# A change to a kernel

A Trainium2 kernel in raw Bass. Each change is traced through the code before it is run; then its result is given, and at the end why.

## The inputs

From the reference program:

~~~python
D_MODEL = 1024
BATCH = 1
SEQ = 1024
DEPTH = 2
DEC_BATCH = 8
DEC_SEQ = 8
PAST_LEN = 8192
PAGE_SIZE = 128
GLA_HEADS = 4
GLA_DK = 32
GLA_DV = 64
GLA_WIDTH = GLA_HEADS * GLA_DV
GLA_LOWRANK = 16
GLA_GATE_TAU = 16.0
GLA_CHUNK = 32
LRU_WIDTH = 256
LRU_BLOCKS = 4
LRU_BLOCK_W = LRU_WIDTH // LRU_BLOCKS
CONV_WIDTH = 4
LRU_C = 8.0
MLA_HEADS = 8
MLA_NOPE = 64
MLA_ROPE = 32
MLA_V = 64
MLA_WIDTH = MLA_HEADS * MLA_V
MLA_Q_LORA = 256
MLA_KV_LORA = 128
ROPE_THETA = 10000.0
ATTN_Q_BLOCK = 128
MIX_WIDTH = GLA_WIDTH + LRU_WIDTH + MLA_WIDTH
D_FF = -(-8 * D_MODEL // (3 * 256)) * 256
DEEPNORM_ALPHA = (2.0 * DEPTH) ** 0.25
DEEPNORM_BETA = (8.0 * DEPTH) ** -0.25
IN_SIZES = (GLA_HEADS * GLA_DK, GLA_HEADS * GLA_DK, GLA_WIDTH, GLA_WIDTH, GLA_LOWRANK,
            LRU_WIDTH, LRU_WIDTH, MLA_Q_LORA, MLA_KV_LORA, MLA_ROPE)
IN_COLS = sum(IN_SIZES)
kernel_name = 'hybrid_gla_rglru_mla_deepnorm_adaln_step'
~~~

The reference program's inputs, by name, type and shape:

~~~text
x_prompt: float32 [1, 1024, 1024]
x_sample: float32 [8, 8, 1024]
c_prompt: float32 [1, 1024]
c_sample: float32 [8, 1024]
state_gla: float32 [2, 8, 4, 32, 64]
state_lru: float32 [2, 8, 256]
state_conv: float32 [2, 8, 3, 256]
cache_ckv: float32 [2, 640, 128, 128]
cache_krope: float32 [2, 640, 128, 32]
page_table: int32 [8, 64]
ln_in_g: float32 [1024]
ln_in_b: float32 [1024]
w_ada: float32 [2, 1024, 6144]
b_ada: float32 [2, 6144]
w_in: float32 [2, 1024, 1712]
gla_w_gate: float32 [2, 16, 128]
gla_b_gate: float32 [2, 128]
gla_norm_g: float32 [2, 64]
lru_conv_w: float32 [2, 4, 256]
lru_conv_b: float32 [2, 256]
lru_w_a: float32 [2, 4, 64, 64]
lru_b_a: float32 [2, 256]
lru_w_x: float32 [2, 4, 64, 64]
lru_b_x: float32 [2, 256]
lru_lambda: float32 [2, 256]
mla_q_norm_g: float32 [2, 256]
mla_w_uq: float32 [2, 256, 8, 96]
mla_kv_norm_g: float32 [2, 128]
mla_w_uk: float32 [2, 128, 8, 64]
mla_w_uv: float32 [2, 128, 8, 64]
w_out: float32 [2, 1024, 1024]
ln1_g: float32 [2, 1024]
ln1_b: float32 [2, 1024]
ffn_w_gu: float32 [2, 1024, 5632]
ffn_w_down: float32 [2, 2816, 1024]
ln2_g: float32 [2, 1024]
ln2_b: float32 [2, 1024]
~~~

## The kernel

This version passes the check below. Parts that the changes do not touch are left out, as marked.

~~~python
from contextlib import ExitStack
import numpy as np
import concourse.bass as bass
from concourse import mybir
F32 = mybir.dt.float32
BF16 = mybir.dt.bfloat16
F32R = mybir.dt.float32r
I32 = mybir.dt.int32
ALU = mybir.AluOpType
ACT = mybir.ActivationFunctionType
AX = mybir.AxisListType
P = 128
D = 1024
KD = D // P
DEPTH = 2
assert DEPTH == 2
TP = 1024
SB, ST = 8, 8
# ... lines 19 to 43 left out
CB = LOWRANK + QL + L + ROPE
# ... lines 45 to 47 left out
M_SH1, M_SC1, M_G1, M_SH2, M_SC2, M_G2 = 0, 8, 16, 24, 32, 40
# ... lines 49 to 92 left out
def build(nc, a, out, n_phys):
    ctx = ExitStack()
    with ctx:
# ... lines 96 to 101 left out
        HT = at("hT", o_ht, [P, KD, T])
# ... lines 103 to 108 left out
        ADA = at("adaT", o, [P, 48, 9]); o += up(48 * 36)
        PRM = at("params", o, [P, Q_N]); o += up(Q_N * 4)
        EPS = at("eps", o, [P, 2]); o += up(32)
# ... lines 112 to 117 left out
        RS = at("ln_rstd", o, [P, 2, 1]); o += up(32)
# ... lines 119 to 138 left out
        def bank(i, n=1):
            return PSUM[:, i:i + n, :].rearrange("p b x -> p (b x)")
# ... lines 141 to 144 left out
        def sem(name):
            s = held[-1].enter_context(nc.semaphore(name))
            taken.append(s.num)
            return s
# ... lines 149 to 172 left out
        def bc(ap, n):
            return ap.unsqueeze(len(ap.shape)).to_broadcast(list(ap.shape) + [n])
# ... lines 175 to 186 left out
        def row_norm(name, y_row, g_row, b_row, added, yc):
# ... lines 188 to 206 left out
            def root(act, blk):
                n = rows(LT_ORDER[blk])
                act.wait_ge(st, blk + 1)
                act.activation(SD[0:n, blk % 2, 0:1], MV[0:n, blk % 2, 1:2], ACT.Sqrt, bias=EPS[0:n, 0:1]).then_inc(sq, 1)
            def finish(dve, lk, blk):
                n = rows(LT_ORDER[blk])
                dve.wait_ge(st, blk + 1)
                dve.scalar_tensor_tensor(y_row(blk)[0:n], halves(ln_psum(blk)[0:n]), MV[0:n, blk % 2, 0:1],
                                         halves(g_row[0:n]), ALU.subtract, ALU.mult).then_inc(nm, 1)
# ... lines 216 to 218 left out
                dve.scalar_tensor_tensor(y_row(blk)[0:n], y_row(blk)[0:n], RS[0:n, blk % 2, :], halves(b_row[0:n]),
                                         ALU.mult, ALU.add).then_inc(yc, 1)
# ... lines 221 to 223 left out
        def group_norm(name, zr, g_col, b_col, sh, sc, added, rows_at, back_psum):
            tr, st, sq, rs, nm = (sem(name + x) for x in ("_rows_in_psum", "_mean_var", "_std", "_rstd", "_row_done"))
            tb, ea, ed, xd, pm = (sem(name + x) for x in (
# ... lines 227 to 246 left out
            def back(pe, g, c):
# ... lines 248 to 252 left out
                if c == 4 and g == 2 and late:
                    pe.wait_ge(ea, 8)
                    pe.wait_ge(ed, 8)
# ... lines 256 to 266 left out
            def scale(dve, lk, blk):
# ... lines 268 to 274 left out
            def root(act, blk):
                n = rows(order[blk])
                act.wait_ge(st, blk + 1)
                act.activation(SD[0:n, blk % 2, 0:1], MV[0:n, blk % 2, 1:2], ACT.Sqrt, bias=EPS[0:n, 0:1]).then_inc(sq, 1)
            def norm(act, blk):
# ... lines 280 to 283 left out
                act.activation(zr(blk)[0:n], halves(ln_psum(blk)[0:n]), ACT.Identity, bias=SD[0:n, blk % 2, 1:2],
                               scale=RS[0:n, blk % 2, :]).then_inc(nm, 1)
            def affine(eng, o, i, k, b):
                if eng is nc.scalar:
                    return eng.activation(o, i, ACT.Identity, bias=b, scale=k)
                return eng.tensor_scalar(o, i, k, b, ALU.mult, ALU.add)
# ... lines 290 to 296 left out
            def modulate(eng, par, g, t0, t1, one=None):
                eng.wait_ge(tb, KD * (g + 1))
                eng.wait_ge(xt[par], 4 * g + 4)
                for k in range(par, KD, 2) if one is None else (par + 2 * one,):
                    affine(eng, HT[:, k, t0:t1], XT[:, k, t0:t1], ADA[:, sc + k, 0:1],
                           ADA[:, sh + k, 0:1]).then_inc(md[par], 1)
# ... lines 303 to 305 left out
            def samples(dve):
                hs = HT[:, :, TP:T].rearrange("p c (b t) -> p c b t", b=SB)
                xs = XT[:, :, TP:T].rearrange("p c (b t) -> p c b t", b=SB)
                dve.wait_ge(ea, 4 * with_samples + 4)
                dve.wait_ge(ed, 4 * with_samples + 4)
                dve.tensor_tensor(hs, xs, bc(ADA[:, sc:sc + KD, 1:9], ST), ALU.mult).then_inc(pm, 1)
                dve.wait_ge(pm, 1)
                dve.tensor_tensor(hs, hs, bc(ADA[:, sh:sh + KD, 1:9], ST), ALU.add).then_inc(md[1], 1)
            def kept(eng, g):
                eng.wait_ge(ea, 4 * g + 4)
                eng.wait_ge(ed, 4 * g + 4)
            def rows_read(pe, blk):
                pe.wait_ge(nm, blk + 1)
            def backs_read(pe, g, c):
                pe.wait_ge(ea, 4 * g + c // 2 + 1)
                pe.wait_ge(ed, 4 * g + c // 2 + 1)
            return turn, back, stats, scale, root, norm, keep, modulate, params, samples, kept, rows_read, backs_read, md
        def modulate_prompt(eng, c, sh, sc):
            i, o = XT[:, c, 0:TP], HT[:, c, 0:TP]
            s, b = ADA[:, sc + c, 0:1], ADA[:, sh + c, 0:1]
            if eng is nc.scalar or c % 2 == 0:
                eng.activation(o, i, ACT.Identity, bias=b, scale=s)
            else:
                eng.tensor_scalar(o, i, s, b, ALU.mult, ALU.add)
        def modulate_samples(eng, done, sh, sc):
            for c in range(KD):
                hs = HT[:, c, TP:T].rearrange("p (b t) -> p b t", b=SB)
                xs = XT[:, c, TP:T].rearrange("p (b t) -> p b t", b=SB)
                eng.tensor_tensor(hs, xs, bc(ADA[:, sc + c, 1:9], ST), ALU.mult).then_inc(done, 1)
            eng.wait_ge(done, KD)
            for c in range(KD):
                hs = HT[:, c, TP:T].rearrange("p (b t) -> p b t", b=SB)
                eng.tensor_tensor(hs, hs, bc(ADA[:, sh + c, 1:9], ST), ALU.add).then_inc(done, 1)
        def residual(eng, lk, done, tmp, ps, c, span, gate):
            t0, w = span
            wp = min(t0 + w, TP) - t0
            ins = eng.scalar_tensor_tensor(XT[:, c, t0:t0 + wp], ps[:, 0:wp], ADA[:, gate + c, 0:1],
                                           XT[:, c, t0:t0 + wp], ALU.mult, ALU.add)
            if wp < w:
                tmp = tmp[:, c % 2, :]
                lk(eng.tensor_tensor(tmp.rearrange("p (b t) -> p b t", b=SB),
                                     ps[:, wp:w].rearrange("p (b t) -> p b t", b=SB),
                                     bc(ADA[:, gate + c, 1:9], ST), ALU.mult))
                ins = eng.tensor_tensor(XT[:, c, TP:T], XT[:, c, TP:T], tmp, ALU.add)
# ... lines 350 to 355 left out
        def ada_vectors(eng, done, ps, m_0, m_1):
            eng.tensor_tensor(ADA[:, m_0:m_1], ps[:, m_0 * 9:m_1 * 9].rearrange("p (m n) -> p m n", n=9),
                              bc(PRM[:, Q_ADA + m_0:Q_ADA + m_1], 9), ALU.add).then_inc(done, 1)
            eng.wait_ge(done, 1)
            for m in (M_SC1, M_SC2):
                if not m_0 <= m < m_1:
                    continue
                eng.tensor_scalar(ADA[:, m:m + 8, :], ADA[:, m:m + 8, :], 1.0, 1.0 / ALPHA, ALU.add,
                                  ALU.mult).then_inc(done, 1)
        def of(name, at=None):
            v = a[name] if name in a else out[name]
            names = "abcdefg"[:len(v.shape) - 1]
            return v[bass.ds(layer[0] if at is None else at, 1)].rearrange(f"o {' '.join(names)} -> (o {names[0]}) {' '.join(names[1:])}")
        layer = [None]
        NA1 = 4
        AV1 = at("ada_rows_first", o_ht + 6 * T * 4, [P, NA1, 512])
        o = max(r1 + up(NBLK * D * 4), o_tokb)
        WADA = at("w_ada_first", o, [P, NA1, 4, KD, P]); o += NA1 * 4 * KD * P * 4
        assert o <= end and NA1 * 512 <= 2 * T
# ... lines 375 to 411 left out
        HIN, HIL = at("h_in_hi", o_hi, [P, KD, T]), at("h_in_lo", o_ht, [P, KD, T])
# ... lines 413 to 417 left out
        WBH0 = at("w_in_B_hi_0", o_bh, [P, KB0, CB])
        o_b = o_bh + up(KB0 * CB * 4)
        WBR, WBL = at("w_in_B", o_tokb - KD * CB * 4, [P, KD, CB]), at("w_in_B_lo", o_tokb - KD * CB * 4, [P, KD, CB])
# ... lines 421 to 463 left out
        def stage_in():
# ... lines 465 to 480 left out
                return 1 if kind == "W" else (i + n if kind == "T" else i) % 2
            rank = [sum(reader(x) == reader(g) for x in range(g + 1)) for g in range(len(items))]
            B_END, A_END = NBLK, at_item[("A", NBLK - 1, 0)] + 1
# ... lines 484 to 489 stand in the diff
                "in_h_rounded", "in_h_rest", "w_B_rounded", "w_B_rest", "w_A_rounded", "w_A_rest", "w_T_rounded", "w_T_rest"))
            s_xs, s_wg, s_li, s_out, s_g1, s_z, s_st, s_cv = (sem(x) for x in (
                "residual_stored", "gate_weights_in", "lru_weights_in", "lru_stored", "glrT_ones", "gv_gg_zeroed",
# ... lines 493 to 496 left out
            def wbh(k):
                return WBH0[:, k, :] if k < KB0 else WBH1[:, k - KB0, :]
# ... lines 499 to 504 left out
            with nc.Block() as block:
                @block.sync
                def _(sp):
                    sp.dma_start(WAR, of("w_in_A")).then_inc(s_wa, 16)
                    if layer[0] == 0:
                        sp.dma_start(CST[:, P:C_SEL], a["consts"][:, P:C_SEL]).then_inc(s_rest, 16)
                    sp.dma_start(PRM[:, 0:Q_ADA + M_G1], of("params")[:, 0:Q_ADA + M_G1]).then_inc(s_p, 16)
                    sp.dma_start(PRM[:, Q_ADA + M_G1:Q_ADA + 48],
                                 of("params", ada_row(M_G1))[:, Q_ADA + M_G1:Q_ADA + 48]).then_inc(s_p, 16)
                    sp.dma_start(PRM[:, Q_ADA + 48:Q_N], of("params")[:, Q_ADA + 48:Q_N]).then_inc(s_p, 16)
                    sp.dma_start(XKEPT, XT.rearrange("p k t -> p (k t)")).then_inc(s_xs, 16)
                    sp.wait_ge(s_xs, 16)
                    sp.dma_start(WG[0:LOWRANK], of("gla_w_gate")).then_inc(s_wg, 16)
                    sp.dma_start(WG[LOWRANK:LOWRANK + 1], of("gla_b_gate")).then_inc(s_wg, 16)
                    sp.dma_start(CVS, of("conv_state")).then_inc(s_li, 16)
                    sp.dma_start(WLRU, of("w_lru")).then_inc(s_li, 16)
                    sp.dma_start(H0, of("lru_state")).then_inc(s_li, 16)
                    sp.dma_start(GN, of("gla_norm_g").partition_broadcast(P)).then_inc(s_li, 16)
                    for j in range(NT):
# ... lines 524 to 530 left out
                        sp.dma_start(WTR[j % 3], of("w_in_T")[:, :, i * P:i * P + P]).then_inc(s_wt[j % 3], 16)
                        if j == 0:
                            sp.dma_start(GK, of("mla_kv_norm_g").partition_broadcast(P)).then_inc(s_mg, 16)
                            sp.dma_start(GQ, of("mla_q_norm_g").partition_broadcast(P)).then_inc(s_mg, 16)
                    sp.wait_ge(s_cv, 1)
                    sp.dma_start(of("conv_out"), CVO).then_inc(s_out, 16)
# ... lines 537 to 539 left out
                    sp.dma_start(of("lru_out"), HN).then_inc(s_out, 16)
# ... lines 541 to 546 left out
                def _(pe):
                    def part(g, k):
                        kind, i, n = items[g]
                        first, last = k == 0, k == KD - 1
                        if kind == "T":
                            t0, w = GROUPS[n]
                            return three_passes(pe, bank(g % 8)[:, 0:w], WTH[i % 3][:, k, :], WTL[i % 3][:, k, :],
                                                HIN[:, k, t0:t0 + w], HIL[:, k, t0:t0 + w], first, last)
                        r, t0 = rows(i), i * P
                        wh, wl, w = (WAH[:, k, :], WAL[:, k, :], CA) if kind == "A" else (wbh(k), WBL[:, k, :], CB)
                        return three_passes(pe, bank(g % 8)[0:r, 0:w], HIN[:, k, t0:t0 + r], HIL[:, k, t0:t0 + r],
# ... lines 558 to 576 left out
                        return ins
                    def lru_gate(g, c, k):
                        w, (t0, n) = k // 3, GROUPS[k % 3]
                        pe.wait_ge(s_li, 64)
# ... lines 581 to 588 stand in the diff
                                ins.then_inc(s_mm, 1)
                    for g in range(8, len(items)):
                        kind, i, n = items[g]
                        was_read(pe, g - 8)
# ... lines 593 to 606 left out
                def read(eng, par, g):
                    def put(o, i, scale=None):
                        if scale is not None and par == 0:
                            return eng.mul(o, i, scale)
                        if scale is not None:
                            return eng.tensor_scalar(o, i, scale, None, ALU.mult)
# ... lines 613 to 620 left out
                    else:
# ... lines 622 to 628 left out
                        else:
                            ins = put(LXP[:, i - 2, 3 + t0:3 + t0 + wp], ps[:, 0:wp])
                            if wp < w:
                                ins = put(LXS[:, i - 2, :, 3:3 + ST],
# ... lines 633 to 635 left out
                def _(act):
# ... lines 637 to 640 left out
                    def latent_squares():
# ... lines 642 to 651 left out
                        act.activation(RQ[:, 0], RQ[:, 0], ACT.Sqrt, scale=1.0 / QL, bias=EPS[:, 1:2]).then_inc(s_mr, 1)
# ... lines 653 to 658 left out
                    def log_gates():
# ... lines 660 to 668 left out
                        for x, (b0, b1) in enumerate(GCHUNKS):
                            n, w = gate_rows(x)
                            v = gx[0:n, b0 * P:b0 * P + w]
                            ins = act.activation(v, v, ACT.Exp, scale=-1.0)
                        lk(ins)
                        for x, (b0, b1) in enumerate(GCHUNKS):
                            n, w = gate_rows(x)
                            v = gx[0:n, b0 * P:b0 * P + w]
                            act.activation(v, v, ACT.Ln, bias=1.0).then_inc(s_a, 1)
                        act.activation(SPL[:, 1, :], SPL[:, 0, :], ACT.Ln, bias=1.0).then_inc(s_sp, 1)
# ... lines 679 to 683 left out
                    def sigmoid(g, c, k):
# ... lines 685 to 689 left out
                        act.activation(dst[:, t0:t0 + n], bank(g % 8)[:, 0:n], ACT.Sigmoid,
                                       bias=PRM[:, b + c:b + c + 1]).then_inc(s_ev[0], 1)
                    def recurrence():
                        act.wait_ge(s_cv, 1)
                        for c in range(2):
                            act.wait_ge(s_l, c + 1)
                            act.activation(LA[:, c], LR[:, c], ACT.Exp, scale=-1.0).then_inc(s_la, 1)
# ... lines 697 to 700 left out
                        for c in range(2):
                            act.wait_ge(s_ix, c + 1)
                            act.activation(LV[c], LR[:, c], ACT.Ln, bias=1.0).then_inc(s_ln, 1)
                        for c in range(2):
                            act.wait_ge(s_ln, c + 1)
                            act.activation(LV[c], LV[c], ACT.Exp, scale=-1.0).then_inc(s_lv, 1)
# ... lines 707 to 710 left out
                    def gelu(g, i, n):
                        t0, w = GROUPS[n]
                        act.wait_ge(s_mn, 1)
# ... lines 714 to 720 stand in the diff
                    for k in range(KD):
                        act.copy(WAH[:, k].bitcast(F32R), WAR[:, k]).then_inc(s_ah, 1)
                    for g, (kind, i, n) in enumerate(items):
# ... lines 724 to 747 left out
                def _(dve):
                    def split(j):
                        dve.wait_ge(s_th, j + 1)
                        dve.tensor_tensor(WTL[j % 3].bitcast(F32R), WTR[j % 3], WTH[j % 3],
                                          ALU.subtract).then_inc(s_tl, 1)
                    def kr_rope():
# ... lines 754 to 764 left out
                        dve.tensor_tensor(k1, k1, KRS[:, 0], ALU.subtract)
# ... lines 766 to 777 left out
                    def gate_kept(g, x):
# ... lines 779 to 782 left out
                        dve.scalar_tensor_tensor(gb[0:n, b0 * P:b0 * P + w], bank(g % 8)[0:n, 0:w], 0.0,
                                                 gx[0:n, b0 * P:b0 * P + w], ALU.min, ALU.subtract).then_inc(s_ev[1], 1)
                    def softplus():
                        dve.wait_ge(s_sp, 1)
                        lk(dve.tensor_scalar(SP8, PRM[:, Q_LAM:Q_LAM + 2], -1.0, 0.0, ALU.mult, ALU.max))
                        lk(dve.tensor_tensor(SP8, SP8, SPL[:, 1, :], ALU.add))
                        lk(dve.tensor_scalar(SP8, SP8, LRU_C, None, ALU.mult))
                    def conv(c):
# ... lines 791 to 794 left out
                        for sample in (False, True):
                            y, ys = XC[:, c, 0:TP], XC[:, c, TP:T].rearrange("p (b t) -> p b t", b=SB)
                            for kk in range(4):
                                w = PRM[:, Q_CW + 4 * c + kk:Q_CW + 4 * c + kk + 1]
                                x, xs = LXP[:, c, kk:kk + TP], LXS[:, c, :, kk:kk + ST]
                                o_, i_ = (ys, xs) if sample else (y, x)
                                if kk == 0:
                                    lk(dve.tensor_scalar(o_, i_, w, PRM[:, Q_CB + c:Q_CB + c + 1], ALU.mult, ALU.add))
                                else:
                                    ins = dve.scalar_tensor_tensor(o_, i_, w, o_, ALU.mult, ALU.add)
# ... lines 805 to 814 left out
                    def scan(c):
# ... lines 816 to 822 left out
                        lk(dve.tensor_tensor(us, us, H0[:, c, :], ALU.add))
                        lk(dve.memset(as_, 0.0))
                        dve.tensor_tensor_scan(XC[:, c], an, u, 0.0, ALU.mult, ALU.add).then_inc(s_h, 1)
                        dve.wait_ge(s_h, c + 1)
                        dve.tensor_copy(HN[:, c, 0:1], XC[:, c, TP - 1:TP])
                        ins = dve.tensor_copy(HN[:, c, 1:9], XC[:, c, TP:T].rearrange(
                            "p (b t) -> p b t", b=SB)[:, :, ST - 1])
# ... lines 830 to 839 stand in the diff
                        dve.tensor_tensor(WAL[:, k].bitcast(F32R), WAR[:, k], WAH[:, k], ALU.subtract).then_inc(s_al, 1)
                    for g, (kind, i, n) in enumerate(items):
                        if (kind, i) == ("A", 6):
# ... lines 843 to 847 left out
                        if (kind, i) == ("A", 3):
                            if layer[0] == 0:
# ... lines 850 to 867 left out
                    for b in range(SB if layer[0] == 0 else 0):
                        dve.tensor_scalar(IDX[:, b, 0:NCH], bc(PT[:, b], NCH), float(2 * NCH), None, ALU.mult)
                        lk(dve.tensor_scalar(IDX[:, b, NCH:NCH + 1], PT[:, b:b + 1], 2.0, None, ALU.mult))
                        lk(dve.tensor_tensor(IDX[:, b, :], IDX[:, b, :], IBASE, ALU.add))
# ... lines 872 to 925 left out
        def stage_gla():
# ... lines 927 to 947 left out
            with nc.Block() as block:
                @block.sync
                def _(sp):
                    ada_load(sp, pairs, s_aw, s_aa, NPA, NWA)
                    sp.dma_start(SSC, of("gla_state")).then_inc(s_si, 16)
                    ada_load(sp, pairs, s_aw, s_aa, NWA, len(pairs))
                    sp.wait_ge(s_s, SEQ.index(SMP) + 1)
                    sp.dma_start(of("gla_sample"), SSC).then_inc(s_out, 16)
                    sp.wait_ge(s_s, NBLK)
                    sp.dma_start(of("gla_prompt"), SR[:, 4 * SMP % 12]).then_inc(s_out, 16)
# ... lines 958 to 1066 left out
                def turned(eng, copy, g, done):
# ... lines 1068 to 1070 left out
                    copy(HT[:, c, b0 * P:b0 * P + w], bank(TURN_BANK[g])[:, 0:w]).then_inc(done, 1)
                @block.scalar
                def _(act):
# ... lines 1074 to 1111 left out
                    def rms(i):
# ... lines 1113 to 1115 left out
                        act.activation(v, v, ACT.Sqrt, scale=1.0 / DV, bias=EPS[:, 1:2]).then_inc(s_sq, 1)
# ... lines 1117 to 1139 left out
                def _(dve):
                    lk = chain(dve, "gla_dve")
                    dve.memset(bank(6)[:, 0:256], 0.0).then_inc(s_az, 1)
                    def first(p):
# ... lines 1144 to 1155 left out
                        if blk == SMP:
# ... lines 1157 to 1159 left out
                            dve.tensor_tensor(K2M, K2[0:TS, p % 2, :].unsqueeze(1).to_broadcast([TS, SB, P]),
                                              bc(CST[0:TS, C_RM:C_RM + SB], P), ALU.mult).then_inc(s_k2, 1)
# ... lines 1162 to 1180 left out
                    def states(p):
# ... lines 1182 to 1184 left out
                        if blk == SMP:
# ... lines 1186 to 1188 left out
                            dve.tensor_tensor(SSC, SSC, bank(4).rearrange("p (b v) -> p b v", b=SB),
                                              ALU.add).then_inc(s_s, 1)
# ... lines 1191 to 1203 left out
                    def squares(i):
# ... lines 1205 to 1210 left out
                        dve.tensor_reduce(GS[:, H_GLA * b0:H_GLA * b1], x.rearrange("p b (h v) -> p (b h) v", h=H_GLA),
                                          AX.X, ALU.add).then_inc(s_n, 1)
# ... lines 1213 to 1224 left out
                    for s in range(1, NBLK + 2):
# ... lines 1226 to 1231 left out
                        if s in MIXED_AT:
                            c = MIXED_AT.index(s)
                            dve.tensor_tensor(HT[:, 2 + c], LG[:, c], XC[:, c], ALU.mult).then_inc(s_mx, 1)
# ... lines 1235 to 1273 left out
        NM = at("mla_neg_max", o_small + 1536, [P, 2])
        SUMS = at("mla_sums", o_small + 1568, [P, 4])
        def stage_mla_prompt():
# ... lines 1277 to 1322 left out
            with nc.Block() as block:
                @block.sync
                def _(sp):
                    sp.dma_start(WUK0, of("mla_w_uk")[:, 0:4 * NOPE]).then_inc(s_inw, 16)
                    sp.dma_start(WUK1, of("mla_w_uk")[:, 4 * NOPE:8 * NOPE]).then_inc(s_inw, 16)
                    sp.dma_start(WUV, of("mla_w_uv")).then_inc(s_inv, 16)
                    sp.dma_start(WUQ, of("mla_w_uq")).then_inc(s_inq, 16)
                    kv, kr = TOKB[:, :, B_KV:B_KV + L], KRN
                    sp.dma_start(of("kr_prompt").rearrange("(b p) l -> p b l", p=P), kr[:, 0:SMP]).then_inc(s_out, 16)
                    sp.dma_start(of("kr_sample"), kr[0:TS, SMP, :]).then_inc(s_out, 16)
                    sp.dma_start(of("ckv_prompt").rearrange("(b p) l -> p b l", p=P), kv[:, 0:SMP]).then_inc(s_out, 16)
                    sp.dma_start(of("ckv_sample"), kv[0:TS, SMP, :]).then_inc(s_out, 16)
# ... lines 1335 to 1338 left out
                def _(pool):
# ... lines 1340 to 1346 left out
                    for n, i in enumerate(on_pool):
# ... lines 1348 to 1352 left out
                        pool.tensor_tensor(QT[64:96, s, t0:t0 + w], QT[64:96, s, t0:t0 + w],
                                           RTMP[64:96, 0:w], ALU.add).then_inc(s_rp, 1)
# ... lines 1355 to 1509 left out
                def _(act):
# ... lines 1511 to 1532 left out
                    def scale(i):
# ... lines 1534 to 1542 left out
                    for i in range(NI):
# ... lines 1544 to 1549 left out
                        act.activation(probs(i)[:, 0:nk], bank(2 * (i % 2), 2)[:, 0:nk], ACT.Exp,
                                       bias=NM[:, i % 2:i % 2 + 1], accum_out=SUMS[:, i % 4:i % 4 + 1]).then_inc(s_ex, 1)
# ... lines 1552 to 1564 left out
                def _(dve):
# ... lines 1566 to 1627 left out
                    dve.tensor_tensor(SNEW.rearrange("p b q -> p (b q)"), bank(7)[0:TS, :],
                                      CST[0:TS, C_SM:C_SM + 512], ALU.add).then_inc(s_nc, 1)
# ... lines 1630 to 1653 left out
        NMR = at("dec_neg_max", o, [P, SB, NCH + 1]); o += up(SB * (NCH + 1) * 4)
        MXD = at("dec_max", o, [P, 2, 1]); o += up(8)
        ALR = at("dec_rescale", o, [P, NS]); o += up(NS * 4)
        LSP = at("dec_sum_part", o, [P, NS]); o += up(NS * 4)
# ... lines 1658 to 1673 left out
        def stage_mla_sample():
# ... lines 1675 to 1686 left out
            def v_kept(eng, copy, h, done):
                eng.wait_ge(s_w, h + 1)
                r = 64 * (h % 2)
                copy(HT[r:r + 64, 4 + h // 2, TP:T], bank(V_BANK[h])[r:r + 64, 0:TS]).then_inc(done, 1)
# ... lines 1691 to 1703 left out
            with nc.Block() as block:
                @block.sync
                def _(sp):
                    sp.wait_ge(s_v, NS - 2)
                    sp.wait_ge(s_s, NS - 1)
                    for k in range(NPRE):
                        sp.dma_start(wo(k)[0][:, 0:KD - 1], w_out_rows(k)[:, 0:KD - 1]).then_inc(s_ow[k], 16)
                        if k == 0:
                            sp.wait_ge(s_v, NS - 1)
                            sp.dma_start(WOR[:, 0, KD - 1], of("w_out")[:, 0:NPRE, D - P:D]).then_inc(s_oe, 16)
# ... lines 1714 to 1851 left out
                def _(act):
# ... lines 1853 to 1864 left out
                    for s in range(NS):
# ... lines 1866 to 1870 left out
                        act.activation(ALR[:, s:s + 1], NMR[:, b, c:c + 1], ACT.Exp, scale=-1.0,
                                       bias=NMR[:, b, c + 1:c + 2]).then_inc(s_al, 1)
                        if s >= 2:
                            act.wait_ge(s_t, 2 * (s - 1))
                        act.activation(PD[:, s % 2].rearrange("p y k -> p (y k)"), bank(3, 2), ACT.Exp,
                                       bias=NMR[:, b, c + 1:c + 2], accum_out=LSP[:, s:s + 1]).then_inc(s_ex, 1)
# ... lines 1877 to 1883 left out
                    act.copy(MXH[:, 0].bitcast(F32R), HT[:, 0]).then_inc(s_fr, 1)
# ... lines 1885 to 1891 left out
                def _(dve):
                    lk = chain(dve, "dec_dve")
                    def new_start():
# ... lines 1895 to 1897 left out
                        dve.tensor_tensor(SN2, SNEW, bc(NMR[0:TS, :, 0], TS), ALU.subtract).then_inc(s_nx, 1)
# ... lines 1899 to 1921 left out
                    def accumulate(s):
                        b = s // NCH
                        dve.wait_ge(s_v, s + 1)
                        dve.scalar_tensor_tensor(ACC[:, b, :], ACC[:, b, :], ALR[:, s:s + 1],
                                                 bank(7)[:, (s % 2) * L:(s % 2) * L + L], ALU.mult, ALU.add).then_inc(s_acc, 1)
                        dve.wait_ge(s_acc, s + 1)
                    def rope_rest(s):
# ... lines 1929 to 1931 left out
                        dve.tensor_tensor(R4L[:, s % 2, :].bitcast(F32R), bank((KG * s + KG - 1) % 3), R4H[:, s % 2, :],
                                          ALU.subtract).then_inc(s_rl, 1)
                    new_start()
                    dve.wait_ge(s_qh, 1)
                    dve.tensor_tensor(QRL.bitcast(F32R), QRB, QRH, ALU.subtract).then_inc(s_ql, 1)
# ... lines 1937 to 1955 left out
                    dve.tensor_tensor(HMX[:, 2].rearrange("p (f q) -> p f q", f=2),
                                      HMX[:, 1, 0:64].unsqueeze(1).to_broadcast([SB, 2, 64]),
                                      HMX[:, 0].rearrange("p (f q) -> p f q", f=2), ALU.subtract).then_inc(s_f, 1)
# ... lines 1959 to 1966 left out
                    dve.tensor_tensor(ACC[:, 0:b], ACC[:, 0:b], bc(FND[:, 0, 0:b], L), ALU.mult).then_inc(s_f, 1)
                    accumulate(NS - 1)
                    dve.tensor_tensor(ACC[:, b:SB], ACC[:, b:SB], bc(FND[:, 0, b:SB], L), ALU.mult).then_inc(s_f, 1)
# ... lines 1970 to 2095 left out
        def stage_out_ffn():
# ... lines 2097 to 2127 left out
            with nc.Block() as block:
                @block.sync
                def _(sp):
# ... lines 2131 to 2174 left out
                    if not final:
                        sp.wait_ge(s_pp, 7 * NPAIR)
                        for k in range(KD):
                            sp.dma_start(WBR[:, k], of("w_in_B", layer[0] + 1)[:, k]).then_inc(s_nb, 16)
# ... lines 2179 to 2311 left out
                def _(act):
# ... lines 2313 to 2407 left out
                    for k in range(1, KD):
                        act.copy(MXH[:, k].bitcast(F32R), HT[:, k]).then_inc(s_xh, 1)
# ... lines 2410 to 2470 left out
                def _(dve):
# ... lines 2472 to 2497 left out
                    def form_rest(pb, p):
                        i = ORDER[pb][p]
                        dve.wait_ge(s_fh, 7 * pb + p + 1)
                        dve.tensor_tensor(form_lo(pb, i).bitcast(F32R), form_raw(pb, i), form_hi(pb, i),
                                          ALU.subtract).then_inc(s_fl, 1)
# ... lines 2503 to 2516 left out
                    def w_rest(j, n):
# ... lines 2518 to 2522 left out
                        dve.tensor_tensor(wg(WGL, m, i, n).bitcast(F32R), wg(WGR, m, i, n), WGH[:, r:r + n],
                                          ALU.subtract).then_inc(s_wl, n)
                    def down_rest(q, c):
                        g, n = KD * q + c, PAIRS[q][1] - PAIRS[q][0]
                        dve.wait_ge(s_dh, g + 1)
                        dve.tensor_tensor(WDL[:, g % NW, 0:n].bitcast(F32R), WDR[:, g % NW, 0:n], WDH[:, g % NW, 0:n],
                                          ALU.subtract).then_inc(s_dl, 1)
                    def tail_rest(h):
                        v = slice(4 * h, 4 * h + 4)
                        dve.wait_ge(s_dh, KD * (NQ - 1) + h + 1)
                        dve.tensor_tensor(WLL[:, v].bitcast(F32R), WLR[:, v], WLH[:, v], ALU.subtract).then_inc(s_dl, 1)
                    def act_rest(m, h):
# ... lines 2535 to 2537 left out
                        dve.tensor_tensor(UL[:, f, v].bitcast(F32R), UR[:, f, v], UH[:, f, v],
                                          ALU.subtract).then_inc(s_ul, 1)
                    def acts_rest(m):
# ... lines 2541 to 2543 left out
                        dve.tensor_tensor(UL[:, f, v].bitcast(F32R), UR[:, f, v], UH[:, f, v], ALU.subtract).then_inc(s_ul, 2)
# ... lines 2545 to 2549 left out
                    def step(m, i):
# ... lines 2551 to 2560 left out
                        if i == 1:
# ... lines 2562 to 2564 left out
                            dve.tensor_tensor(u2, p, u1, ALU.add).then_inc(s_u2, 1)
                            if m > m0:
                                acts_rest(m - 1)
                        if i == 2:
                            dve.wait_ge(s_u2, m + 1)
                            dve.tensor_tensor(u3, p, u2, ALU.add).then_inc(s_u3, 1)
                        if i == 3:
                            dve.wait_ge(s_u3, m + 1)
                            dve.tensor_tensor(UTS[:, 2:4, 0:w], p.unsqueeze(1).to_broadcast([P, 2, w]), UTS[:, 1:4:2, 0:w],
                                              ALU.add).then_inc(s_c22, 1)
                        if i == 4:
                            dve.tensor_tensor(u1, p, u1, ALU.add).then_inc(s_c11, 1)
                        if i == 5:
                            dve.wait_ge(s_c22, m + 1)
                            dve.tensor_tensor(u3, p, u3, ALU.add).then_inc(s_c21, 1)
                        if i == 6:
                            dve.wait_ge(s_c22, m + 1)
                            dve.tensor_tensor(u2, p, u2, ALU.add).then_inc(s_c12, 1)
# ... lines 2583 to 2682 left out
                    for k in range(1, KD):
                        dve.wait_ge(s_xh, k)
                        dve.tensor_tensor(MXL[:, k].bitcast(F32R), HT[:, k], MXH[:, k], ALU.subtract).then_inc(s_xl, 1)
                        dve.wait_ge(s_oh, k)
                        dve.tensor_tensor(wo(k)[1].bitcast(F32R), wo(k)[0], wo_hi(k), ALU.subtract).then_inc(s_ol, 1)
# ... lines 2688 to 2748 left out
        def stage_start():
# ... lines 2750 to 2752 left out
            s_w = [sem(f"w_ada_{j}_in") for j in range(NA1)]
# ... lines 2754 to 2756 left out
                "ada_rows_in_psum", "ada_rows_kept", "ada_turned", "ada_ready"))
            st, sq, rs, nm = (sem("ln_in" + x) for x in ("_mean_var", "_std", "_rstd", "_row_done"))
            tb, ea, ed, xd, pm = (sem("ln_in" + x) for x in (
# ... lines 2760 to 2766 stand in the diff
                return sum(kept_by(x) == kept_by(g) for x in range(g + 1))
            N_ACT, N_DVE = (sum(kept_by(g) == x for g in range(len(gg))) for x in range(2))
# ... lines 2769 to 2775 stand in the diff
                eng.wait_ge(tb, g + 1)
                f(XT[:, c, t0:t0 + w], back_bank(g)[:, 0:w], PRM[:, Q_LN1G + c:Q_LN1G + c + 1],
                  PRM[:, Q_LN1B + c:Q_LN1B + c + 1]).then_inc((ea, ed)[kept_by(g)], 1)
            with nc.Block() as block:
                @block.sync
                def _(sp):
# ... lines 2782 to 2788 left out
                    for j in range(NA1):
                        for i, m in enumerate(first_m(j)[0::2]):
                            sp.dma_start(WADA[:, j, 2 * i:2 * i + 2], a["w_ada"][DEPTH - 1, m:m + 2].rearrange(
                                "m p k n -> p m k n")).then_inc(s_w[j], 16)
                    sp.dma_start(PRM[:, Q_ADA:Q_ADA + 48], a["params"][DEPTH - 1, :, Q_ADA:Q_ADA + 48]).then_inc(s_ap, 16)
                    sp.dma_start(IBASE, a["idx_base"]).then_inc(s_pt, 16)
# ... lines 2795 to 2803 stand in the diff
                    act.activation(SROW, CROW, ACT.Silu).then_inc(s_cv, 1)
                    def norm(blk):
                        n = rows(blk)
                        act.wait_ge(rs, blk + 1)
                        act.activation(Z[0:n, blk, :], Z[0:n, blk, :], ACT.Identity, bias=SD[0:n, blk % 2, 1:2],
                                       scale=RS[0:n, blk % 2, :]).then_inc(nm, 1)
                    act.wait_ge(s_eps, 1)
                    for blk in range(NBLK):
                        n = rows(blk)
                        act.wait_ge(st, blk + 1)
                        act.activation(SD[0:n, blk % 2, 0:1], MV[0:n, blk % 2, 1:2], ACT.Sqrt,
                                       bias=EPS[0:n, 0:1]).then_inc(sq, 1)
# ... lines 2816 to 2822 left out
                    for j, (g0, g1) in enumerate(STAGES):
                        for g in range(g0, g1):
                            if kept_by(g) == 0:
                                keep(act, g, lambda o, i, k, b: act.activation(o, i, ACT.Identity, bias=b, scale=k))
                        kept_row(j)
                    act.wait_ge(ea, N_ACT)
# ... lines 2829 to 2835 stand in the diff
                def _(pe):
                    pe.wait_ge(s_id, 16)
                    pe.wait_ge(s_cv, 1)
                    for c in range(KD):
                        ins = pe.transpose(bank(4)[:, c * 9:c * 9 + 9], SROW[:, c * P:c * P + P], CST[0:9, C_ID:C_ID + 9])
                    ins.then_inc(s_cp, 1)
# ... lines 2842 to 2844 left out
                        pe.wait_ge(s_w[j], 32)
                        for k in range(KD):
                            ins = ada_quarter(pe, bank(j).rearrange("p (m n) -> p m n", m=4), WADA[:, j, :, k, :], k)
                        ins.then_inc(s_acc, 1)
# ... lines 2849 to 2856 stand in the diff
                                               CST[0:r_, C_ID:C_ID + r_])
                        ins.then_inc(tb, 1)
                    def rows_turned(j):
                        pe.wait_ge(s_row, j + 1)
# ... lines 2861 to 2876 left out
                def _(dve):
# ... lines 2878 to 2880 left out
                    dve.memset(bank(0, NA1), 0.0).then_inc(s_z, 1)
# ... lines 2882 to 2908 left out
                    for g in range(len(gg)):
                        if kept_by(g) == 1:
                            keep(dve, g, lambda o, i, k, b: dve.tensor_scalar(o, i, k, b, ALU.mult, ALU.add))
                    dve.wait_ge(s_ap, 16)
                    dve.wait_ge(ed, N_DVE)
                    dve.wait_ge(ea, N_ACT)
                    for j in range(NA1):
                        sh, sc = (slice(m, m + 2) for m in first_m(j)[0::2])
                        dve.wait_ge(s_done, j + 1)
                        for m in (sh, sc):
                            x = 2 * (m == sc)
                            ins = dve.tensor_tensor(ADA[:, m], bank(j)[:, x * 9:x * 9 + 18].rearrange(
                                "p (m n) -> p m n", n=9), bc(PRM[:, Q_ADA + m.start:Q_ADA + m.stop], 9), ALU.add)
                        ins.then_inc(s_add, 1)
                        dve.wait_ge(s_add, 2 * j + 1)
                        dve.tensor_scalar(ADA[:, sc], ADA[:, sc], 1.0, 1.0 / ALPHA, ALU.add, ALU.mult).then_inc(s_add, 1)
                        dve.wait_ge(s_add, 2 * j + 2)
                        modulate_prompt(dve, 2 * j + 1, M_SH1, M_SC1)
                        c = slice(2 * j, 2 * j + 2)
# ... lines 2928 to 2935 stand in the diff
            run(stage_in)
            run(stage_gla)
            run(stage_mla_prompt)
            run(stage_mla_sample)
            run(stage_out_ffn)
def kernel(**inputs):
# ... lines 2942 to 2965 left out
    arrays = {
# ... lines 2967 to 2977 left out
        "w_in_B": by_k(np.concatenate([glr, dq, dkv, kr], -1)),
# ... lines 2979 to 3025 left out
~~~

## The check

Each version is built for the chip and then run in the instruction-level simulator with its race detector on. The run must end, and the outputs must be finite and agree with the reference within bounds. A version can fail by a data race, a semaphore race, a deadlock, NaN or inf, wrong values, a read of memory that it has not written, or a refusal by the build. The simulator fills memory that was never written with NaN and refuses most reads of bytes that still belong to an earlier tile. The race detector takes semaphore waits and drains, with what follows from them, as order. Queue order serves between TensorE's matmuls and transposes, except in the row-tile case below; on another engine it does not order a compute instruction's write after an earlier compute instruction's read, whatever the distance. It also counts as data races, when nothing orders them, two engines on one PSUM bank and 32-partition quadrant, reads included; two matmuls from different row tiles of one tiling mode into one bank and quadrant; and two Pool instructions in which different Q7 cores both read or both write the same 16 partitions, the cores being counted from each operand's start partition. A wait on an engine's compute instruction covers its earlier compute instructions. Most reads of SBUF or PSUM bytes last written under another tensor's name are refused, padding included.

## Change 1, to the kernel above

~~~diff
--- before.py
+++ after.py
@@ -484,6 +484,7 @@
             def t_end(j):
                 return at_item[("T", j, 2)] + 1
             s_rest = sem("consts_in")
+            k_0 = 1 if layer[0] == 0 else 0
             s_fa = sem("first_pairs_in")
             s_wa, s_wt, s_p = sem("w_in_A_in"), [sem(f"w_in_T_{i}_in") for i in range(3)], sem("params_in")
             s_hh, s_hl, s_bh, s_bl, s_ah, s_al, s_th, s_tl = (sem(x) for x in (
@@ -581,8 +582,9 @@
                         pe.wait_ge(s_xc, c + 1)
                         return pe.matmul(bank(g % 8)[:, 0:n], WLRU[:, w, c, :], XC[:, c, t0:t0 + n], start=True, stop=True)
                     for k in range(KD):
-                        pe.wait_ge(s_hl, k + 1)
-                        pe.wait_ge(s_bl, k + 1)
+                        if k >= k_0:
+                            pe.wait_ge(s_hl, k + 1 - k_0)
+                            pe.wait_ge(s_bl, k + 1 - k_0)
                         for g in range(8):
                             ins = part(g, k)
                             if k == KD - 1:
@@ -714,7 +716,7 @@
                         act.wait_ge(s_mm, g + 1)
                         act.activation(LG[:, TSEQ[i] - 4, t0:t0 + w], bank(g % 8)[:, 0:w],
                                        ACT.Gelu_apprx_tanh).then_inc(s_ev[0], 1)
-                    for k in range(KD):
+                    for k in range(k_0, KD):
                         act.copy(wbh(k).bitcast(F32R), WBR[:, k]).then_inc(s_bh, 1)
                         act.copy(HIN[:, k].bitcast(F32R), HT[:, k]).then_inc(s_hh, 1)
                     act.wait_ge(s_wa, 16)
@@ -830,10 +832,10 @@
                         if c == 1:
                             ins.then_inc(s_hn, 1)
                     lk = chain(dve, "in_dve")
-                    for k in range(KD):
-                        dve.wait_ge(s_bh, k + 1)
+                    for k in range(k_0, KD):
+                        dve.wait_ge(s_bh, k + 1 - k_0)
                         dve.tensor_tensor(WBL[:, k].bitcast(F32R), WBR[:, k], wbh(k), ALU.subtract).then_inc(s_bl, 1)
-                        dve.wait_ge(s_hh, k + 1)
+                        dve.wait_ge(s_hh, k + 1 - k_0)
                         dve.tensor_tensor(HIL[:, k].bitcast(F32R), HT[:, k], HIN[:, k], ALU.subtract).then_inc(s_hl, 1)
                     for k in range(KD):
                         dve.wait_ge(s_ah, k + 1)
@@ -2760,7 +2762,8 @@
                 "_back_in_psum", "_back_act", "_back_dve", "_params", "_modulated"))
             gg = [(c, n) for n in range(3) for c in range(KD)]
             STAGES = [(0, 8), (8, 16), (16, 24)]
-            s_wb = sem("w_in_B_in")
+            s_wb = [sem("w_in_B_0_in"), sem("w_in_B_in")]
+            s_h0, s_w0 = sem("in_h_0_rounded"), sem("w_B_0_rounded")
             def kept_by(g):
                 return 1 if g < 3 else (g + 1) % 2
             def kept_rank(g):
@@ -2769,7 +2772,7 @@
             def first_m(j):
                 return [m + x for m in (M_SH1, M_SC1) for x in (2 * j, 2 * j + 1)]
             def back_bank(g):
-                return bank(5 + g % 3)
+                return bank(4 + g % 4)
             def keep(eng, g, f):
                 c, n = gg[g]
                 t0, w = GROUPS[n]
@@ -2795,9 +2798,10 @@
                     sp.dma_start(PT, a["page_of"]).then_inc(s_pt, 16)
                     sp.wait_ge(tb, len(gg))
                     for k in range(KD):
-                        sp.dma_start(WBR[:, k], of("w_in_B", 0)[:, k]).then_inc(s_wb, 16)
+                        sp.dma_start(WBR[:, k], of("w_in_B", 0)[:, k]).then_inc(s_wb[k > 0], 16)
                     sp.wait_ge(s_pt, 32)
-                    sp.wait_ge(s_wb, 16 * KD)
+                    sp.wait_ge(s_wb[0], 16)
+                    sp.wait_ge(s_wb[1], 16 * (KD - 1))
                 @block.scalar
                 def _(act):
                     act.wait_ge(s_cr, 16)
@@ -2829,7 +2833,11 @@
                     act.wait_ge(ed, N_DVE)
                     for j in range(NA1):
                         if j == NA1 - 1:
+                            act.wait_ge(pm, 2)
+                            act.copy(HIN[:, 0].bitcast(F32R), HT[:, 0]).then_inc(s_h0, 1)
                             kept_row(j)
+                            act.wait_ge(s_wb[0], 16)
+                            act.copy(WBH0[:, 0].bitcast(F32R), WBR[:, 0]).then_inc(s_w0, 1)
                         act.wait_ge(s_add, 2 * j + 2)
                         modulate_prompt(act, 2 * j, M_SH1, M_SC1)
                 @block.tensor
@@ -2849,8 +2857,8 @@
                     def back(g):
                         c, n = gg[g]
                         t0, w = GROUPS[n]
-                        if g >= 3:
-                            pe.wait_ge((ea, ed)[kept_by(g - 3)], kept_rank(g - 3))
+                        if g >= 4:
+                            pe.wait_ge((ea, ed)[kept_by(g - 4)], kept_rank(g - 4))
                         for t in range(t0, t0 + w, P):
                             r_ = min(P, t0 + w - t)
                             ins = pe.transpose(back_bank(g)[:, t - t0:t - t0 + r_], Z[0:r_, t // P, c * P:c * P + P],
@@ -2928,8 +2936,13 @@
                         hs = HT[:, c, TP:T].rearrange("p c (b t) -> p c b t", b=SB)
                         xs = XT[:, c, TP:T].rearrange("p c (b t) -> p c b t", b=SB)
                         dve.tensor_tensor(hs, xs, bc(ADA[:, sc, 1:9], ST), ALU.mult).then_inc(pm, 1)
-                        dve.wait_ge(pm, j + 1)
-                        dve.tensor_tensor(hs, hs, bc(ADA[:, sh, 1:9], ST), ALU.add)
+                        dve.wait_ge(pm, 2 * j + 1)
+                        dve.tensor_tensor(hs, hs, bc(ADA[:, sh, 1:9], ST), ALU.add).then_inc(pm, 1)
+                        if j == NA1 - 2:
+                            dve.wait_ge(s_h0, 1)
+                            dve.tensor_tensor(HIL[:, 0].bitcast(F32R), HT[:, 0], HIN[:, 0], ALU.subtract)
+                    dve.wait_ge(s_w0, 1)
+                    dve.tensor_tensor(WBL[:, 0].bitcast(F32R), WBR[:, 0], WBH0[:, 0], ALU.subtract)
         run(stage_start)
         for i_layer in range(DEPTH):
             layer[0] = i_layer
~~~

### Trace

1. Hunks in diff order.
 - `k_0` in stage_in: 1 in layer 0, else 0.
 - PE loop: no waits at k=0 in layer 0; `s_hl`, `s_bl` thresholds shift by `k_0`.
 - ACT loop: `wbh(k)` and `HIN[:, k]` start at `k_0`.
 - DVE loop: `WBL`, `HIL` start at `k_0`; `s_bh`, `s_hh` thresholds shift.
 - stage_start: `s_wb` becomes a pair; new `s_h0`, `s_w0`.
 - `back_bank`: banks 5..7 become banks 4..7.
 - SP: DMA k=0 on `s_wb[0]`, the other seven on `s_wb[1]`; final waits 16 and 112.
 - ACT, j=3: wait `pm` 2, copy `HT[:, 0]` to `HIN[:, 0]`, then `kept_row(3)`, wait `s_wb[0]`, copy `WBR[:, 0]` to `WBH0[:, 0]`.
 - PE `back`: reuse distance 3 becomes 4.
 - DVE: a second `pm` increment per j; `HIL[:, 0]` at j=2; `WBL[:, 0]` after the loop.

2. Stage_in counts. In layer 0, k runs 1..7 on ACT and DVE, so `s_bh`, `s_hh`, `s_bl`, `s_hl` each end at 7. DVE at k=1 waits `s_bh` 1, at k=4 waits 4, at k=7 waits 7. PE at k=0 waits for nothing, at k=1 waits 1, at k=7 waits 7. In layer 1, `k_0` is 0 and the old counts return. Whether a left-out line waits on the full count of 8 is not shown. The printed counts agree.

3. Who writes the k=0 operands that PE now reads without a wait? `HIN[:, 0]`, `HIL[:, 0]`, `WBH0[:, 0]` and `WBL[:, 0]` are all written in stage_start, under the names PE reads; `wbh(0)` is `WBH0[:, 0]` because k=0 is below KB0. `HIL` shares `o_ht` with `HT`, and `WBL` shares its address with `WBR`. So chunk 0 of `hT` and `w_in_B` now carries the other name when stage_in begins. The stage_in loops that read `HT[:, k]` and `WBR[:, k]` skip k=0 in layer 0, so no printed line reads chunk 0 under the old name. The stage boundary separates writer and reader, as it must for `HT` and `WBR` across stages. Closed on the printed lines.

4. `s_wb`. DMA k=0 brings `s_wb[0]` to 16, and ACT and SP wait for 16. Seven DMAs bring `s_wb[1]` to 112, and SP waits for 16*7 = 112. Each wait asks for the full total of its semaphore, so the Trainium skill's DMA warning about partial counts on a shared semaphore is respected.

5. Bank 4. It holds the 72 columns of conditioning transposes ended by `ins.then_inc(s_cp, 1)`, and `back(0)` now writes it with no wait. Could that hit the reader of those columns? The `ada_quarter` matmuls need the conditioning data taken out of bank 4, so PE must wait for that evacuation before them. The lines giving that wait and the order of the calls are left out. Reuse itself agrees: g=4 waits for the keeper of g=0, g=5 for g=1, g=23 for g=19, through `kept_rank(g - 4)` on the matching semaphore. Banks 0..3 remain the ada banks. No fault can be shown here.

6. `pm`. For j=0 the multiply brings 1, DVE waits 1, and the add brings 2. For j=1 it waits 3 and ends at 4. For j=3 it waits 7 and ends at 8. All increments come from DVE, in order. ACT's wait for 2 therefore means the sample columns of chunks 0 and 1 are finished. No semaphore race.

7. Cycle check. ACT reaches j=3 after `s_add` 6, which DVE raises at j=2 before its wait on `s_h0`. ACT then needs `pm` 2, raised by DVE at j=0. The copy raises `s_h0`, and DVE moves on to j=3 and waits `s_done` 4. That follows from `kept_row(3)`, which ACT issues after the copy without depending on DVE's j=3. ACT's wait on `s_wb[0]` depends on SP's DMA, which waits only for `tb` 24 among printed lines. DVE's final wait on `s_w0` depends on ACT alone. No cycle is visible.

8. DVE's operands at j=2. `HT[:, 0]` has prompt columns from ACT and sample columns from DVE. `s_h0` is raised by the ACT copy, so the wait covers ACT's earlier modulate. ACT's own wait on `pm` 2 carries DVE's sample add back to DVE. `HIN[:, 0]` is the copy's output. The in-place write over `HT[:, 0]` follows ACT's read through the same semaphore. Closed. The `WBL[:, 0]` line closes likewise: ACT waited for the DMA, then raised `s_w0`.

9. ACT's own operand. The copy reads all T columns of `HT[:, 0]`. Columns TP..T are DVE's and are covered by `pm` 2. Columns 0..TP come from `modulate_prompt(act, 2 * j, M_SH1, M_SC1)` at j=0, that is `eng.activation(o, i, ACT.Identity, bias=b, scale=s)` with o = `HT[:, 0, 0:TP]`. What orders that write before the copy's read on the same engine? The activation carries no `then_inc`.

10. An indirect order is sought. ACT from j=0 on: wait `s_add` 2, modulate chunk 0; wait `s_add` 4, modulate chunk 2; wait `s_add` 6, modulate chunk 4; wait `pm` 2; copy. None of the three modulates increments anything, and `kept_row(0..2)` stand before all of them, in the STAGES loop. `kept_row(3)` stands after the copy. So ACT signals nothing between the write and the read.
 DVE's loop is printed in full: its waits at j=0..2 are `s_done`, `s_add` and `pm`, then `s_h0`, which comes from the copy itself. Neither `s_add` 6 nor `pm` 2 can descend from ACT's modulate of chunk 0. Nothing orders the pair but the ACT queue.

11. Does the queue serve? The check accepts semaphore waits and drains, and grants queue order to TensorE alone. The Trainium skill's VectorE page warns that a same-engine read after write needs a semaphore, reporting a case where a ScalarE accumulator output was read stale; it also reports that one intervening DVE op removed the staleness on silicon. Here two ACT activations intervene, so the chip may well give right data, but that is not an order the check lists. The kernel itself waits on its own ACT results with one other activation between: `act.wait_ge(s_ln, c + 1)` stands before the `Exp` on `LV[c]`, for c=0 with the other chunk's `Ln` between.

12. Remaining places. In the passing version stage_in's ACT read `HT[:, 0]` across the stage boundary, so this read moved from behind a boundary to behind a bare queue. The addresses `o_hi` and `o_bh` are left out, so overlap of `HIN[:, 0]` or `WBH0[:, 0]` with `Z` or `WADA` cannot be settled. ACT has waited `ea` and `ed` in full, so the `Z` transposes are done by then.

13. Weighing. Counts, cycle, DMA totals and DVE operands close. The ACT copy of `HT[:, 0]` reads columns 0..TP written three activations earlier on ACT with no increment, wait or drain between; it holds on every schedule. The forecast is a data race in SBUF on `hT` chunk 0. The doubt left is whether the detector lets a same-engine read after write pass at this distance.

Verdict before the run: it fails with a data race (chance of passing: 27 in 100).

### Result

The version failed with a data race.

~~~text
RaceCondition: Single-core race (core 0)
READ(hT_50) without proper synchronization with prior op WRITE(hT_50) which is Activation instruction #34, but this READ is only synchronized with Activation instructions through #33.
Prior Instruction I-338 : ACT Activation wait:S[ada_ready]>=2 out=[dt.float32@hT_50_set:[[8704, 128], [1, 1024]]] in=[dt.float32@xT_49_set:[[8704, 128], [1, 1024]], dt.float32@adaT_55_set:[[432, 128], [1, 1]], dt.float32@adaT_55_set+72:[[432, 128], [1, 1]], 0] func=ActivationFunctionType.Identity 
Current Instruction I-344 : ACT TensorCopy wait:S[ln_in_modulated]>=2 out=[dt.float32r@h_in_hi_82_set:[[8704, 128], [1, 1088]]] in=[dt.float32@hT_50_set:[[8704, 128], [1, 1088]]]  update:S[in_h_0_rounded]++1
~~~

## Trying a fix

Steps 9 and 10 found this: I-338, Activation #34, is the j = 0 modulate (`ada_ready` 2), and I-344 is the copy after `pm` 2. Its order reaches only #33. The repair must supply a completion signal from #34 and a wait before the copy.

~~~diff
--- before.py
+++ after.py
@@ -325,7 +325,6 @@
             s, b = ADA[:, sc + c, 0:1], ADA[:, sh + c, 0:1]
             if eng is nc.scalar or c % 2 == 0:
-                eng.activation(o, i, ACT.Identity, bias=b, scale=s)
-            else:
-                eng.tensor_scalar(o, i, s, b, ALU.mult, ALU.add)
+                return eng.activation(o, i, ACT.Identity, bias=b, scale=s)
+            return eng.tensor_scalar(o, i, s, b, ALU.mult, ALU.add)
         def modulate_samples(eng, done, sh, sc):
             for c in range(KD):
@@ -2835,4 +2834,5 @@
                         if j == NA1 - 1:
                             act.wait_ge(pm, 2)
+                            act.wait_ge(s_h0, 1)
                             act.copy(HIN[:, 0].bitcast(F32R), HT[:, 0]).then_inc(s_h0, 1)
                             kept_row(j)
@@ -2840,5 +2840,7 @@
                             act.copy(WBH0[:, 0].bitcast(F32R), WBR[:, 0]).then_inc(s_w0, 1)
                         act.wait_ge(s_add, 2 * j + 2)
-                        modulate_prompt(act, 2 * j, M_SH1, M_SC1)
+                        ins = modulate_prompt(act, 2 * j, M_SH1, M_SC1)
+                        if j == 0:
+                            ins.then_inc(s_h0, 1)
                 @block.tensor
                 def _(pe):
@@ -2940,5 +2942,5 @@
                         dve.tensor_tensor(hs, hs, bc(ADA[:, sh, 1:9], ST), ALU.add).then_inc(pm, 1)
                         if j == NA1 - 2:
-                            dve.wait_ge(s_h0, 1)
+                            dve.wait_ge(s_h0, 2)
                             dve.tensor_tensor(HIL[:, 0].bitcast(F32R), HT[:, 0], HIN[:, 0], ALU.subtract)
                     dve.wait_ge(s_w0, 1)
~~~

The chunk 0 modulate brings `s_h0` to 1, ACT waits for 1, the copy brings it to 2, and DVE waits for 2 before it overwrites `HT[:, 0]`. Both increments are ACT's, the second after ACT's wait, so the count neither races nor closes a cycle. What remains is a fault that the first one hid: the left-out `o_hi` and `o_bh` may place the early `HIN` or `WBH0` writes over live bytes. That risk looks moderate. Chance of passing: 80 in 100.

The patched version passed the check.

The run confirms the forecast for the simulator: the data race is gone and no hidden fault showed; the patched version was not run on a chip. The patch cures the fault with a real completion signal, and DVE's raised threshold of 2 still names the same copy. The signal need not have come from #34 itself, as the text before the patch says: an increment on a later ACT activation before the copy, or a drain, would also have ordered the write. It gives up no part of the change. The doubt about `o_hi` and `o_bh` rested on left-out lines, and the check found no fault there.

## Why change 1 failed

The rule that decides the case is the check's: semaphore waits and drains, with what follows from them, give order, and between compute instructions queue order serves only for TensorE's matmuls and transposes, except in the row-tile case that the check names. A wait on another engine's semaphore orders an earlier ACT write only if the awaited count descends from that write or from a later ACT instruction.

In the passing kernel the first rounding of `HT[:, 0]` stood in stage_in, a separate stage and Block from the modulate, so the stage boundary protected the read.

On a chip the matter is unclear. The Trainium skill's VectorE page reports a stale ScalarE accumulator output without a semaphore, but one intervening DVE op removed the staleness there, and here two ACT activations intervene.

The trace in hindsight. The forecast was right, and steps 9 and 10 decided it.

One phrase is false. Step 13 says there is "no increment, wait or drain between" the write and the copy; ACT does wait there, on `s_add` 4, `s_add` 6 and `pm` 2, as step 10 lists, but none of these waits descends from the write. The count of "three activations earlier" holds: before the copy come the modulates of chunks 4, 2 and 0, so the write is the third back.

The result settles the doubt in step 13 about distance: the detector does not accept it. The patched version keeps bank 4, the `pm` counts, `s_wb` and the shifted thresholds and passes, so the doubts of steps 2, 5 and 12, which rested on left-out lines, close for the simulator.

To carry over. When a read is moved from a later stage to the engine that produced part of the data, check that a wait before the read descends from the producing instruction, or from a later compute instruction on that engine, or that a drain stands between them; other ACT instructions between them are not order to the detector.
